# A change to a kernel

A Trainium2 kernel in raw Bass. Each change is traced through the code before it is run; then its result is given, and at the end why.

## The inputs

From the reference program:

~~~python
D_MODEL = 2048
BATCH = 1
SEQ = 256
DEPTH = 1
CHUNK = 64
D_MIX = D_MODEL
D_LRU = D_MIX // 2
N_LRU_HEADS = 8
LRU_HEAD_DIM = D_LRU // N_LRU_HEADS
D_SC = D_MIX - D_LRU
N_SC_GROUPS = 16
SC_GROUP_DIM = D_SC // N_SC_GROUPS
LRU_CONV_W = 4
SC_CONV_W = 3
RG_C = 8.0
D_FF = 5632
EPS = 1e-6
D_IN = 2 * D_LRU + 3 * D_SC
kernel_name = "hybrid_rglru_shortconv_macaron_block"
_drawn_inputs = setup_inputs
def setup_inputs(seed: int = 0) -> dict:
    key = jax.random.key(seed)
    ks = jax.random.split(key, 32)
    f32 = jnp.float32
    def nrm(k, shape, fan_in):
        return jax.random.normal(k, shape, f32) * (fan_in ** -0.5)
    def gain(k, shape):
        return 1.0 + 0.05 * jax.random.normal(k, shape, f32)
    L = DEPTH
    u = jax.random.uniform(ks[20], (L, D_LRU), f32, 0.9, 0.999)
    a0 = u ** (1.0 / RG_C)
    lam = jnp.log(a0) - jnp.log1p(-a0)
    return {
        "x": jax.random.normal(ks[0], (BATCH, SEQ, D_MODEL), f32),
        "ffn1_pre_g": gain(ks[1], (L, D_MODEL)),
        "ffn1_w_gate": nrm(ks[2], (L, D_MODEL, D_FF), D_MODEL),
        "ffn1_w_up": nrm(ks[3], (L, D_MODEL, D_FF), D_MODEL),
        "ffn1_w_down": nrm(ks[4], (L, D_FF, D_MODEL), D_FF),
        "ffn1_post_g": gain(ks[5], (L, D_MODEL)),
        "mix_pre_g": gain(ks[6], (L, D_MODEL)),
        "w_in": nrm(ks[7], (L, D_MODEL, D_IN), D_MODEL),
        "lru_conv_w": nrm(ks[8], (L, LRU_CONV_W, D_LRU), LRU_CONV_W),
        "lru_conv_b": 0.01 * jax.random.normal(ks[9], (L, D_LRU), f32),
        "lru_w_r": nrm(ks[10], (L, N_LRU_HEADS, LRU_HEAD_DIM, LRU_HEAD_DIM), LRU_HEAD_DIM),
        "lru_b_r": 0.01 * jax.random.normal(ks[11], (L, N_LRU_HEADS, LRU_HEAD_DIM), f32),
        "lru_w_i": nrm(ks[12], (L, N_LRU_HEADS, LRU_HEAD_DIM, LRU_HEAD_DIM), LRU_HEAD_DIM),
        "lru_b_i": 0.01 * jax.random.normal(ks[13], (L, N_LRU_HEADS, LRU_HEAD_DIM), f32),
        "lru_lambda": lam,
        "sc_conv_w": nrm(ks[14], (L, SC_CONV_W, D_SC), SC_CONV_W),
        "w_out": nrm(ks[15], (L, D_MIX, D_MODEL), D_MIX),
        "mix_post_g": gain(ks[16], (L, D_MODEL)),
        "ffn2_pre_g": gain(ks[17], (L, D_MODEL)),
        "ffn2_w_gate": nrm(ks[18], (L, D_MODEL, D_FF), D_MODEL),
        "ffn2_w_up": nrm(ks[19], (L, D_MODEL, D_FF), D_MODEL),
        "ffn2_w_down": nrm(ks[21], (L, D_FF, D_MODEL), D_FF),
        "ffn2_post_g": gain(ks[22], (L, D_MODEL)),
    }
def setup_inputs(seed=0):
    import zlib
    import numpy as np
    out = dict(_drawn_inputs(seed))
    spreads = {}
    factors = {'lru_conv_b': 3.309, 'lru_b_r': 64.0, 'lru_b_i': 52.549, 'ffn2_post_g': 3.577}
    for name, (base, spread) in spreads.items():
        noise = np.random.default_rng([zlib.crc32(name.encode()), seed]).standard_normal(out[name].shape)
        drawn = base * np.exp(spread * noise) if base else spread * noise
        out[name] = __import__('jax').numpy.asarray(drawn.astype(out[name].dtype))
    for name, factor in factors.items():
        out[name] = (out[name] * factor).astype(out[name].dtype)
    return out
~~~

## The kernel

This version passes the check below. Parts that the changes do not touch are left out, as marked.

~~~python
import concourse.bass as bass
from concourse import mybir
from contextlib import ExitStack
import math
P = 128
TOK = 2
W = 512
GK = 2
SLOTS = 4
EPS = 1e-6
def hybrid_block_kernel(nc, x, f1_pre, f1_wg, f1_wu, f1_wd, f1_post, mix_pre, w_in, conv_w, conv_b,
                        w_r, b_r, w_i, b_i, lam, sc_w, w_out, mix_post, f2_pre, f2_wg, f2_wu, f2_wd,
# ... lines 13 to 21 left out
    T = TOK * P
    KD, KF = D // P, F // P
# ... lines 24 to 27 left out
    GP, GF = KD // GK, KF // GK
# ... lines 29 to 37 left out
    before, uses, last_use, count = [], [], [None] * SLOTS, [0] * SLOTS
# ... lines 39 to 108 left out
    with ctx:
        def sb(name, shape, dt=f32):
            return ctx.enter_context(nc.sbuf_tensor(name, shape, dt))
        def sem(name):
            return ctx.enter_context(nc.semaphore(name))
        ring_at = (nc.sbuf_base + 31) // 32 * 32
        raw = sb("raw", [P, SLOTS, GK, W])
        w_hi = sb("w_hi", [P, SLOTS, GK, W], f32r)
        w_lo = sb("w_lo", [P, SLOTS, GK, W], f32r)
# ... lines 118 to 149 left out
        hT_hi, hT_lo, o = hT_all[:, 0], hT_all[:, 1], o // 2
        hT32, _ = at("hT32", [P, KF, T], o)
        xf, o = at("xf", [P, n_forms, 2, P], 0, f32r)
        xf32, _ = at("xf32", [P, n_forms, 2, P], 0)
        x32, _ = at("x32", [P, KD, T], o)
        tsum, _ = at("tsum", [P, 2, 3, W], o)
# ... lines 156 to 160 left out
        ring = 4 * SLOTS * GK * W
# ... lines 162 to 175 left out
        d_raw = [over(f"d_raw{n}", [P, 4, W], f32, a) for n, (a, _) in enumerate(d_places)]
        d_lo = [over(f"d_lo{n}", [P, 4, W], f32r, a) for n, (a, _) in enumerate(d_places)]
        d_hi = [over(f"d_hi{n}", [P, 4, W], f32r, a) for n, (_, a) in enumerate(d_places)]
# ... lines 179 to 188 left out
        def ds_before(g):
            return DS[DS.index(g) - 1]
        def kept(c):
            return (hid, hid_x)[c]
        def unit(ring_of, p):
            return ring_of[p % 4 // 2][:, p % 2]
        def half(q):
            return (act_g, act_x) if q[1] % 2 == 0 else (hid, hid_x)
        def product(q, b):
            return half(q)[b // 2][:, b % 2]
        o = 4 * KD * T
        pad = TAPS_A - 1
        xc, o = at("xc", [P, MC, T], o)
        rr, o = at("rr", [P, MC, T], o)
        ii, o = at("ii", [P, MC, T], o)
        gl0, o = at("gl0", [P, MC, T], o)
        gl1, o = at("gl1", [P, MC, T], o)
        xpad, o = at("xpad", [P, MC, pad + T], o)
        assert o <= 4 * KF * T
        o = 4 * KF * T + 4 * KD * T
        aa, o = at("aa", [P, MC, T], o)
        bb, o = at("bb", [P, MC, T], o)
        cc, o = at("cc", [P, MC, T], o)
        yc, o = at("yc", [P, MC, T], o)
        yy, o = at("yy", [P, MC, T], o)
        w_ri, o = at("w_ri", [P, 2, HEADS, P], o)
        gl = (gl0, gl1)
        ps = ctx.enter_context(nc.psum_tensor("ps", [P, 8 * W], f32))
        XP, HD = 4, 6
        def bank(n, width=W, start=0):
            if isinstance(n, int):
                return ps[:, n * W + start:n * W + start + width]
            return ps[:, ds(n * W + start, width)]
        def columns(n, width=W):
            return slice(n * width, n * width + width) if isinstance(n, int) else ds(n * width, width)
        def part(t):
            return slice(t * P, t * P + P)
        raw_full = [sem(f"raw_full{s}") for s in range(SLOTS)]
        hi_ready = sem("hi_ready")
        lo_ready = sem("lo_ready")
        w_used = sem("w_used")
        tok0_done = sem("tok0_done")
        x_in = [sem(f"x_in{k}") for k in range(TOK * NC)]
        table_in = sem("table_in")
        small_a_in, small_b_in = sem("small_a_in"), sem("small_b_in")
        heads_in, gpost_in = sem("heads_in"), sem("gpost_in")
        pool_set = sem("pool_set")
        pads_set = sem("pads_set")
        small_xp = sem("small_xp")
        cst_ready = sem("cst_ready")
        sq_done = sem("sq_done")
        fg_done = sem("fg_done")
        tot_post = sem("tot_post")
        eps_set = sem("eps_set")
        rstd_post = sem("rstd_post")
        resid_new = sem("resid_new")
        blk_xp = sem("blk_xp")
        blk_hi = sem("blk_hi")
        blk_lo = sem("blk_lo")
        blk_sq = sem("blk_sq")
        tot_pre, mean_pre = sem("tot_pre"), sem("mean_pre")
        rstd_pre = sem("rstd_pre")
        silu_done = sem("silu_done")
        hid_done = sem("hid_done")
        hid_xp = sem("hid_xp")
        hT_hi_done = sem("hT_hi_done")
        hT_lo_done = sem("hT_lo_done")
        z_out = sem("z_out")
        z_xp = sem("z_xp")
        z_taken = sem("z_taken")
        step = sem("step")
        lam_neg = sem("lam_neg")
        lam_sig = sem("lam_sig")
        xc_ready = sem("xc_ready")
        head_mm = sem("head_mm")
        head_sig = sem("head_sig")
        tanh_done = sem("tanh_done")
        a_done = sem("a_done")
        sqrt_done = sem("sqrt_done")
        y_ready = sem("y_ready")
# ... lines 269 to 274 stand in the diff
        pair_used = sem("pair_used")
        unit_hi, unit_lo = sem("unit_hi"), sem("unit_lo")
        unit_used = sem("unit_used")
        sums_done = sem("sums_done")
        t_hi_done, t_lo_done = sem("t_hi_done"), sem("t_lo_done")
        bank_done = sem("bank_done")
        m1_out = sem("m1_out")
        evac = sem("evac")
        act_ready = sem("act_ready")
        pair_hid = sem("pair_hid")
        hT_out = sem("hT_out")
        x32_done = sem("x32_done")
        form_sum, form_hi, form_lo = sem("form_sum"), sem("form_hi"), sem("form_lo")
        resid_kept, resid_back = sem("resid_kept"), sem("resid_back")
        d_full = [sem(f"d_full{n}") for n in range(4)]
        d_hi_done, d_lo_done, d_used = sem("d_hi_done"), sem("d_lo_done"), sem("d_used")
        d_sums = sem("d_sums")
        d_b12 = [sem(f"d_b12_{n}") for n in range(2)]
        d_pair = [sem(f"d_pair{n}") for n in range(2)]
        d_u1 = sem("d_u1")
        dsum_hi_done, dsum_lo_done = sem("dsum_hi_done"), sem("dsum_lo_done")
        d_form, d_form_hi, d_form_lo = sem("d_form"), sem("d_form_hi"), sem("d_form_lo")
        n1_done, n1_out = sem("n1_done"), sem("n1_out")
        n6_done, n7_done = sem("n6_done"), sem("n7_done")
        rest_ready = sem("rest_ready")
        rest_added = sem("rest_added")
        kept_out = sem("kept_out")
        pair_done = sem("pair_done")
        def seven(q, p):
            return p in SEVEN[q[1]]
        def d_loaded(f, p):
            loads = [32 if g in DS else 16 for g in range(p % 4, NU, 4)]
            return f * sum(loads) + sum(loads[:p // 4 + 1])
        def pair_sem(f, g):
            return (ds_count(f, g) - 1) % 2
        def d_pair_sum(f, g):
            n = (ND - NF_D) * f + DS.index(g)
            return d_pair[n % 2], 16 * (n // 2 + 1)
        def u1_by_dve(f, g):
            return g >= GF and g in DS
        def u1_count(f, g):
            return NF_D * f + DS.index(g) - (ND - NF_D) + 1
        def d_pairs(f, g):
            return 16 * ((ds_count(f, g) - 1) // 2 + 1)
        def d_count(f, p):
            return NU * f + p + 1
        def ds_count(f, p):
            return ND * f + DS.index(p) + 1
        def unit_count(f, q, p):
            return lin(q, GP, UNITS * f + p + 1)
        def turns(q, a, b):
            it, c = q
            return b if isinstance(it, int) else it * a + b
        def seven_place(q, p):
            return first_seven[q[1]] + SEVEN[q[1]].index(p)
        def seven_count(f, q, p):
            return turns(q, turn_sevens, NS * f + seven_place(q, p) + 1)
        def sums_count(f, q, p, back=0):
            return turns(q, 2 * turn_sevens, 2 * (NS * f + seven_place(q, p) + 1) - back)
        def seven_sem(q, p):
            return seven_place(q, p) % 2
        def pair_count(f, q, p):
            units = [p in SEVEN[c] for c in range(HALVES)]
            return turns(q, 16 * sum(units[1:1 + TURN]), 16 * (sum(units) * f + sum(units[:q[1] + 1])))
        def raw_loads(c, p):
            return [32 if r in SEVEN[c] else 16 for r in range(p % 4, p + 1, 4)]
        def raw_count(f, q, p):
            halves = [sum(raw_loads(c, p % 4 + 4)) for c in range(HALVES)]
            return turns(q, sum(halves[1:1 + TURN]),
                         sum(halves) * f + sum(halves[:q[1]]) + sum(raw_loads(q[1], p)))
        def two_back(f, q, p):
            n = seven_place(q, p) - 2
            c = max(c for c in range(HALVES) if first_seven[c] <= n)
            return unit_count(f, (q[0], c), SEVEN[c][n - first_seven[c]])
        BLOCKS = [(0, 0), (0, 1), (1, 0), (1, 1), (0, 2), (0, 3), (1, 2), (1, 3)]
        NBLK = len(BLOCKS)
        CONV_W, CONV_B, B_R, B_I, LAM, SC_W = (
            3 * KD + HEADS * n for n in (0, TAPS_A, TAPS_A + 1, TAPS_A + 2, TAPS_A + 3, TAPS_A + 4))
        HI_FIRST = ("split:0 hi:0 split:1 hi:1 split:2 split:3 hi:2 hi:3 split:4 hi:4 split:5 hi:5 "
                    "split:6 split:7 hi:6 hi:7")
# ... lines 355 to 376 left out
        def _(sync):
# ... lines 378 to 395 left out
            def load_chunk(pl, w, c, js):
                for j in js:
                    load(pl, j, w[:, GK * j:GK * j + GK, columns(c)])
            def ffn(f):
# ... lines 400 to 418 left out
                for g in range(NU):
# ... lines 420 to 426 left out
                    k, b = GK * KK[g], d_raw[d_place(g)]
# ... lines 428 to 433 left out
                    else:
                        sync.dma_start(b.rearrange("p (k n) c -> p k (n c)", k=GK),
                                       w_down[:, k:k + GK, first:first + 2 * W]).then_inc(d_full[g % 4], 16)
                pl = Place(down)
                for j in range(2 * SLOTS):
                    if j < SLOTS:
                        if j % 2 == 0:
                            sync.wait_ge(d_used, d_count(f, NU - 4 + j // 2))
                        sync.dma_start(raw[:, pl.slot(j)], w_down[:, GK * j:GK * j + GK, columns(2)]
                                       ).then_inc(raw_full[pl.slot(j)], 16)
                    else:
                        load(pl, j, w_down[:, GK * (j - SLOTS):GK * (j - SLOTS) + GK, columns(3)])
# ... lines 446 to 450 left out
            def load_half(f, w, q):
                it, c = q
                for p in range(GP):
# ... lines 454 to 466 left out
                    if seven(q, p):
# ... lines 468 to 472 left out
                        sync.dma_start(raw_u[:, B12], w[:, GK * p + 1, cols(1, 1)]).then_inc(pair_raw[p], 16)
                    if q[1] or p >= 4:
                        sync.wait_ge(unit_used, unit_count(f, q, p - 4))
                    if seven(q, p):
                        sync.dma_start(raw_u[:, B21:B22 + 1].rearrange("p n c -> p (n c)"),
                                       w[:, GK * p, cols(0, 2)]).then_inc(unit_raw[p % 4], 16)
                        sync.dma_start(raw_u[:, B11], w[:, GK * p + 1, cols(0, 1)]).then_inc(unit_raw[p % 4], 16)
                    else:
                        sync.dma_start(raw_u.rearrange("p (k n) c -> p k (n c)", k=GK),
                                       w[:, GK * p:GK * p + GK, cols(0, 2)]).then_inc(unit_raw[p % 4], 16)
# ... lines 483 to 505 left out
        def _(pool):
# ... lines 507 to 528 left out
            def forms(f):
                for k, (t, c) in enumerate(BLOCKS):
                    pool.wait_ge(blk_lo, NBLK * 2 * f + k + 1)
                    tiles = slice(MC * c, MC * c + MC)
                    pool.tensor_tensor(x32[:, tiles, part(t)], xT_hi[:, tiles, part(t)].bitcast(f32),
                                       xT_lo[:, tiles, part(t)].bitcast(f32), ALU.add).then_inc(x32_done, 1)
# ... lines 535 to 537 left out
                def tile(p, k, t):
                    return x32[:, 2 * p + k:KD:4, part(t)]
                base = NF * f
                pool.tensor_tensor(form("D1", 0), tile(0, 1, 0), tile(0, 1, 1), ALU.subtract).then_inc(form_sum, 1)
                pool.tensor_tensor(xf32[:, FORM[0, "D2"], 1], x32[:, 0, part(0)], x32[:, 0, part(1)], ALU.subtract
# ... lines 543 to 554 left out
                pool.tensor_tensor(one("S1"), x32[:, 7, part(1)], x32[:, 6, part(1)], ALU.add).then_inc(form_sum, 1)
                pool.wait_ge(form_sum, base + 8)
                pool.tensor_tensor(one("S2"), one("S1"), x32[:, 7, part(0)], ALU.subtract).then_inc(form_sum, 1)
                pool.wait_ge(form_sum, base + 9)
                pool.tensor_tensor(one("S4"), x32[:, 6, part(0)], one("S2"), ALU.subtract).then_inc(form_sum, 1)
            def pair_sum(f, q, p):
                first = W + 2 * W * (q // 2)
                pool.wait_ge(pair_raw[p], pair_count(f, (0, q), p))
                pool.dma_start(unit(u_raw, p)[:, B12], ffn_w[f][q % 2][:, GK * p + 1, first:first + W],
# ... lines 564 to 569 left out
            def down_pairs(f):
                for g in DS:
# ... lines 572 to 575 left out
                    pool.dma_start(d_raw[d_place(g)][:, B12], ffn_w[f][2][:, GK * KK[g] + 1, first:first + W],
# ... lines 577 to 592 left out
        def _(act):
# ... lines 594 to 616 left out
            def block_hi(r, k):
                t, c = BLOCKS[k]
                act.wait_ge(blk_xp, NBLK * r + k + 1)
                for m in range(MC):
                    f = MC * c + m
                    ins = sc.activation(xT_hi[:, f, part(t)], bank(2 * c + t, P, m * P), ACT.Copy,
# ... lines 623 to 643 left out
            def hidden_copy(f, r, src, first, t):
                act.wait_ge(hid_xp, r)
                tiles = slice(first, first + MC) if isinstance(first, int) else ds(first, MC)
                sc.copy(hT32[:, tiles, part(t)], bank(src).rearrange("p (m q) -> p m q", q=P)).then_inc(hT_out, 1)
# ... lines 648 to 742 left out
            def hidden_hi(f, b):
# ... lines 744 to 746 left out
                sc.copy(hT_hi[:, tiles], hT32[:, tiles]).then_inc(hT_hi_done, 1)
# ... lines 748 to 919 left out
        def _(dve):
# ... lines 921 to 951 left out
            def block_lo(r, k):
                t, c = BLOCKS[k]
                dve.wait_ge(blk_hi, NBLK * r + k + 1)
                for m in range(MC):
                    f = MC * c + m
                    ins = ve.scalar_tensor_tensor(out=xT_lo[:, f, part(t)], in0=bank(2 * c + t, P, m * P),
                                                  scalar=cst[:, r * KD + f:r * KD + f + 1],
                                                  in1=xT_hi[:, f, part(t)].bitcast(f32),
# ... lines 960 to 994 left out
            def hidden_lo(f, b):
# ... lines 996 to 999 left out
                ve.tensor_tensor(hT_lo[:, tiles], hT32[:, tiles], hT_hi[:, tiles].bitcast(f32), ALU.subtract
# ... lines 1001 to 1184 left out
            def down_form(f, n, late=False):
                units = D_FORMS[late]
                def tile(k, t):
                    first = GK * (SLOTS + 2 * units.start) + k
                    return hT32[:, first:first + 2 * GK * (units.stop - units.start - 1) + 1:2 * GK, part(t)]
# ... lines 1190 to 1295 left out
                    src = xpad[:, m, first_col + k:first_col + k + T]
                    wk = cst[:, weights + HEADS * k:weights + HEADS * k + 1]
                    if k == 0 and bias is not None:
                        ins = ve.tensor_scalar(dst[:, m], src, wk, bias, ALU.mult, ALU.add)
                    elif k == 0:
                        ins = ve.tensor_scalar(dst[:, m], src, wk, None, ALU.mult)
                    else:
                        ins = ve.scalar_tensor_tensor(out=dst[:, m], in0=src, scalar=wk, in1=dst[:, m],
                                                      op0=ALU.mult, op1=ALU.add)
                    if k == taps - 1 and done is not None:
                        ins.then_inc(done, 1)
                    else:
                        chain(ins)
            def lru_conv(jc, m):
                hd = jc * MC + m
                dve.wait_ge(z_taken, 2 * Z.index(("lru", jc)) + 2)
                if jc:
                    dve.wait_ge(head_mm, MC * jc)
                conv(xc, m, 0, TAPS_A, CONV_W + hd, cst[:, CONV_B + hd:CONV_B + hd + 1], xc_ready)
            def lru(jc, what):
                if what == "ix":
                    dve.wait_ge(head_sig, jc * MC + MC)
                    chain(ve.tensor_tensor(ii[:], ii[:], xc[:], ALU.mult))
                elif what == "b":
                    dve.wait_ge(sqrt_done, jc + 1)
                    chain(ve.scalar_tensor_tensor(out=bb[:], in0=aa[:], scalar=1.0, in1=bb[:],
                                                  op0=ALU.add, op1=ALU.mult))
                    chain(ve.tensor_tensor(bb[:], bb[:], ii[:], ALU.mult))
                elif what[0] == "s":
                    for m in (int(what[1]), int(what[1]) + 1):
                        chain(ve.tensor_tensor_scan(out=yc[:, m], data0=aa[:, m], data1=bb[:, m], initial=0.0,
                                                    op0=ALU.mult, op1=ALU.add))
                else:
                    if jc:
                        dve.wait_ge(y_lo, jc)
                    ve.tensor_tensor(yy[:], yc[:], gl[jc][:], ALU.mult).then_inc(y_ready, 1)
            def z_take(q):
                kind, jc = Z[q]
                if kind not in ("x", "b"):
                    return
                dve.wait_ge(z_xp, q + 1)
                if kind == "x":
                    dve.wait_ge(z_taken, 2 * q)
                elif kind == "b":
                    dve.wait_ge(y_lo, 2 + jc)
                for h in range(2):
                    src = bank(XP + h).rearrange("p (m q) -> p m q", q=T)
                    dst = slice(2 * h, 2 * h + 2)
                    if kind == "x":
                        ve.tensor_tensor(xpad[:, dst, pad:], src, cc[:, dst], ALU.mult).then_inc(z_taken, 1)
                    else:
                        ve.tensor_tensor(yy[:, dst], src, yc[:, dst], ALU.mult).then_inc(z_taken, 1)
                if kind == "b":
                    dve.wait_ge(z_taken, 2 * q + 2)
                    dve.sem_inc(y_ready, 1)
            def short_conv(jc, m):
                ft = jc * MC + m
                dve.wait_ge(z_taken, 2 * Z.index(("x", jc)) + 2)
                dve.wait_ge(y_ready, 2 + jc)
                conv(yc, m, pad + 1 - TAPS_B, TAPS_B, SC_W + ft, None)
            LRU_CONV = {(Z.index(("lru", jc)) + 2, 1 + m): (jc, m) for jc in range(JC) for m in range(MC)}
            LRU = {(5, 0): (0, "ix"),
                   (5, 7): (0, "b"), (6, 0): (0, "s0"), (6, 1): (0, "s2"), (6, 2): (0, "y"),
                   (7, 0): (1, "ix"),
                   (7, 3): (1, "b"), (7, 4): (1, "s0"), (7, 5): (1, "s2"), (7, 6): (1, "y")}
            SHORT = {(7, 7): ((0, 0),), (8, 0): ((0, 1),), (8, 1): ((0, 2),), (8, 2): ((0, 3),),
                     (NZ, 0): ((1, 0),), (NZ, 1): ((1, 1),), (NZ, 2): ((1, 2),), (NZ, 3): ((1, 3),)}
            def mixer_steps(q, j):
                if (q, j) == (1, 4):
                    pre_norm(1)
                if (q, j) in Z_TAKE:
                    z_take(Z_TAKE[q, j])
                if (q, j) in LRU:
                    lru(*LRU[q, j])
                if (q, j) in LRU_CONV:
                    lru_conv(*LRU_CONV[q, j])
                for jc, m in SHORT.get((q, j), ()):
                    short_conv(jc, m)
                if (q, j) in Y_PART:
                    n = Y_PART[q, j]
# ... lines 1376 to 1381 stand in the diff
            ffn(0)
            hand_over(1)
            for q in range(1, NZ):
                for j in range(GP):
                    mixer_steps(q, j)
                    split(Place(starts["in"] + GP * q), j)
            for j in range(GP):
                mixer_steps(NZ, j)
                split(Place(starts["out"]), j)
            summed_chunks(1, starts["out"], GP, 5)
            ffn(1)
            for t in range(TOK):
                add_rest(1, t, NC - 1)
                post_norm(2, t)
                gain_bank(2, NC - 1, t)
                for c in range(NC):
                    update(2, NC * t + c, t, c)
        @block.tensor
        def _(pe):
            te = nc.tensor
            def products(pl, j, hi, lo, kt, t, dst, start, stop):
                s = pl.slot(j)
                for k in range(GK):
                    xh, xl = hi[:, kt + k, part(t)], lo[:, kt + k, part(t)]
                    te.matmul(dst, xh, w_hi[:, s, k], start=start and k == 0, stop=False)
                    te.matmul(dst, xh, w_lo[:, s, k], start=False, stop=False)
                    last = te.matmul(dst, xl, w_hi[:, s, k], start=False, stop=stop and k == GK - 1)
                return last
            def group(pl, j, hi, lo, jk, n_groups, banks):
                pe.wait_ge(lo_ready, pl.count(j))
                for t in range(TOK):
                    last = products(pl, j, hi, lo, GK * jk, t, banks[t], jk == 0, jk == n_groups - 1)
                last.then_inc(w_used, 1)
            def last_groups(pl, j0, hi, lo, n_groups, banks, at_group=None, r=None):
                for t in range(TOK):
                    for j in range(j0, n_groups):
                        if r and t == 1 and j == j0 + 2:
                            block_transpose(r, 0)
                        if t == 0:
                            if at_group:
                                at_group(j)
                            pe.wait_ge(lo_ready, pl.count(j))
                        last = products(pl, j, hi, lo, GK * j, t, banks[t], j == 0, j == n_groups - 1)
                        if t == TOK - 1:
# ... lines 1426 to 1431 stand in the diff
                    pe.wait_ge(resid_new, NBLK * (r - 1) + k + 1)
                else:
                    pe.wait_ge(x_in[k], 16)
                for m in range(MC):
                    last = te.transpose(bank(2 * c + t, P, m * P), resid[:, t, c * W + m * P:c * W + m * P + P],
                                        ident[:])
                last.then_inc(blk_xp, 1)
            def first_chunk(r):
                pl = Place(starts[PHASE[r]])
                def mm(k, h):
                    t, c = BLOCKS[k]
                    j = 2 * c + h
                    pe.wait_ge(lo_ready, pl.count(j))
                    pe.wait_ge(blk_lo, NBLK * r + k + 1)
                    last = products(pl, j, xT_hi, xT_lo, GK * j, t, bank(t), j == 0, j == GP - 1)
# ... lines 1447 to 1454 stand in the diff
                mm(1, 0)
                block_transpose(r, 3)
                mm(1, 1)
                for k in range(2, NBLK):
                    mm(k, 0)
                    if k + 2 < NBLK:
                        block_transpose(r, k + 2)
                    mm(k, 1)
            def summed_chunks(g0, n_groups, r):
                def chunk(pl, n, r=None):
                    banks = (bank(n * 2), bank(n * 2 + 1))
                    for j in range(n_groups - 4):
                        group(pl, j, hT_hi, hT_lo, j, n_groups, banks)
                    last_groups(pl, n_groups - 4, hT_hi, hT_lo, n_groups, banks, r=r)
                with pe.Fori(0, NC - 2) as it:
                    chunk(Place(g0 + n_groups, it, n_groups), it + 1)
                chunk(Place(g0 + (NC - 1) * n_groups), NC - 1, r)
            def hidden_transpose(f, t):
                pe.wait_ge(hid_done, TOK * (f + 1))
                if t:
                    pe.wait_ge(hT_out, ROUNDS * f + t)
                for m in range(MC):
                    last = te.transpose(bank(XB, P, m * P), hid[:, t, m * P:m * P + P], ident[:])
                last.then_inc(hid_xp, 1)
            def pair_transpose(f, q, n, dst):
                t, k = n // 2, n % 2
                pe.wait_ge(pair_hid, lin(q, 1, TOK * PAIRS * f + t - 1))
                if dst == XB:
                    pe.wait_ge(hT_out, lin(q, TOK, ROUNDS * f + n - TOK))
                for m in range(MC):
                    last = te.transpose(bank(dst, P, m * P), half((0, 1))[t][:, k, m * P:m * P + P], ident[:])
                last.then_inc(hid_xp, 1)
            def three(dst, xs, hi, lo, start, stop):
                te.matmul(dst, xs[0], hi, start=start, stop=False)
                te.matmul(dst, xs[0], lo, start=False, stop=False)
                return te.matmul(dst, xs[1], hi, start=False, stop=stop)
            def half_unit(f, q, p):
                c = q[1]
                a12, a22, a11, a21 = ((xT_hi[:, 2 * p + k, part(t)], xT_lo[:, 2 * p + k, part(t)])
                                      for k in range(2) for t in range(2))
                def form(name):
                    n = FORM[p, name]
                    return xf[:, n, 0], xf[:, n, 1]
                def raw_of(b):
                    return unit(u_hi, p)[:, b], unit(u_lo, p)[:, b]
                def plain(m, x1, b1, x2, b2):
                    three(bank(m), x1, *raw_of(b1), c == 0 and p == 0, False)
                    return three(bank(m), x2, *raw_of(b2), False, p == GP - 1)
                pe.wait_ge(unit_lo, unit_count(f, q, p))
                if c == 0 and p < 3:
                    pe.wait_ge(form_lo, NF * f + (2, 4, 7)[p])
                elif c == 1 and p == 3:
                    pe.wait_ge(form_lo, NF * (f + 1))
                if not seven(q, p):
                    end = p == GP - 1
                    last = plain(M3, form("D1"), B12, form("D2"), B22)
                    if end:
                        last.then_inc(bank_done, 1)
                    last = plain(M2, a11, B11, a12, B21)
                    if end:
                        last.then_inc(bank_done, 1)
                    last = plain(M5, a21, B12, a22, B22)
                    if end:
                        last.then_inc(bank_done, 1)
                    last = plain(M4, a21, B11, a22, B21)
                    last.then_inc(unit_used, 1)
                    return
                first, end = p == SEVEN[c][0], p == SEVEN[c][-1]
                emptied = first and c > 0
                done = EVAC * (HALVES * f - 1)
                u = seven_sem(q, p)
                def sum_of(b):
                    return t_hi[u][:, b], t_lo[:, u, b]
                def m1():
                    if emptied:
                        pe.wait_ge(m1_out, lin(q, 1, HALVES * f))
                    last = three(bank(M1), a11, *raw_of(B11), first, end)
                    if end:
                        last.then_inc(bank_done, 1)
                def m5():
# ... lines 1535 to 1571 left out
            def ffn(f):
                up, down = starts[f"up{f + 1}"], starts[f"down{f + 1}"]
                first_chunk(2 * f)
                if f == 0:
                    pe.wait_ge(small_b_in, 16 * 8)
                    te.transpose(bank(7, NB), small_b[:], ident[0:NB, 0:NB]).then_inc(small_xp, 1)
# ... lines 1578 to 1601 left out
            def down_unit(f, g):
                k0, first, last_of_pair = GK * KK[g], g in (0, GF), g == GF - 1
                a12, a22, a11, a21 = ((hT_hi[:, k0 + k, part(t)], hT_lo[:, k0 + k, part(t)])
                                      for k in range(GK) for t in range(TOK))
                b21, b22, b11, b12 = ((d_hi[d_place(g)][:, b], d_lo[d_place(g)][:, b]) for b in (B21, B22, B11, B12))
                def plain(n, x1, b1, x2, b2):
                    three(d_bank(g, n), x1, *b1, first, False)
                    last = three(d_bank(g, n), x2, *b2, False, last_of_pair)
                    if last_of_pair:
                        last.then_inc(pair_done, 1)
                    return last
                pe.wait_ge(d_lo_done, d_count(f, g))
                if g not in DS:
                    plain(N2, a11, b11, a12, b21)
                    plain(N4, a21, b11, a22, b21)
                    plain(N3, a11, b12, a12, b22)
                    three(d_bank(g, N8), a21, *b12, first, False)
                    last = three(d_bank(g, N8), a22, *b22, False, last_of_pair)
                    last.then_inc(d_used, 1)
                    return
                first, end = g in (DS[0], GF + 3), g in (DS[ND - NF_D - 1], DS[-1])
                def form(n):
                    m = (KK[g] - SLOTS) // 2
                    return xg[:, m, n, 0], xg[:, m, n, 1]
                def sum_of(b):
                    return dsum_hi[:, b], dsum_lo[:, b]
                if g == DS[0]:
                    pe.wait_ge(hT_out, ROUNDS * (f + 1))
                    pe.wait_ge(d_form_lo, 8 * f + 4)
                elif g == DS[ND - NF_D - 1]:
                    pe.wait_ge(d_form_lo, 8 * f + 8)
                elif first:
                    pe.wait_ge(fg_done, TOK * NC * 2 * f + 2 * TOK)
                last = three(d_bank(g, N1), a11, *b11, first, end)
                if end and g > GF:
                    last.then_inc(n1_done, 1)
                three(d_bank(g, N2), a12, *b21, False, False)
                three(d_bank(g, N3), form(S4), *b22, False, False)
                three(d_bank(g, N5), form(S1), *b12, first, end)
                pe.wait_ge(dsum_lo_done, ds_count(f, g))
                last = three(d_bank(g, N6), form(S2), *sum_of(U2), first, end)
                if end:
                    last.then_inc(n6_done, 1)
                last = three(d_bank(g, N7), form(D1), *sum_of(V3), first, end)
                if end:
                    last.then_inc(n7_done, 1)
                three(d_bank(g, N4), a22, *sum_of(V4), False, False).then_inc(d_used, 1)
            def down_last(f, pl, r):
                for j in range(SLOTS):
                    pe.wait_ge(lo_ready, pl.count(j))
                    for t in range(TOK):
                        last = products(pl, j, hT_hi, hT_lo, GK * j, t, bank((N2, N4)[t]), False, j == SLOTS - 1)
                    last.then_inc(w_used, 1)
                for t in range(TOK):
                    for j in range(SLOTS, 2 * SLOTS):
                        if r and t == 1 and j == SLOTS + 3:
                            block_transpose(r, 0)
                        if t == 0:
                            pe.wait_ge(lo_ready, pl.count(j))
                        last = products(pl, j, hT_hi, hT_lo, GK * (j - SLOTS), t, bank((N3, N8)[t]), False,
                                        j == 2 * SLOTS - 1)
                        if t == TOK - 1:
                            last.then_inc(w_used, 1)
                    if t == 0:
                        last.then_inc(tok0_done, 1)
            def z_transpose(q):
                pe.wait_ge(z_out, TOK * (q + 1))
                if q:
                    pe.wait_ge(z_taken, 2 * q)
                for t in range(TOK):
                    for m in range(MC):
                        last = te.transpose(bank(XP + m // 2, P, (m % 2) * T + t * P),
                                            hid[:, t, m * P:m * P + P], ident[:])
                last.then_inc(z_xp, 1)
            def head_products(jc, ms):
                for m in ms:
                    hd = jc * MC + m
                    pe.wait_ge(xc_ready, hd + 1)
                    pe.wait_ge(heads_in, 32)
                    if hd >= 2:
                        pe.wait_ge(head_sig, hd - 1)
                    for n in range(2):
                        last = te.matmul(bank(HD + m % 2, T, n * T), w_ri[:, n, hd], xc[:, m],
                                         start=True, stop=True)
# ... lines 1686 to 1691 stand in the diff
            pe.wait_ge(cst_ready, 1)
            ffn(0)
            first_chunk(1)
            for q in range(1, NZ):
                pl = Place(starts["in"] + GP * q)
                if q > 1:
                    pe.wait_ge(z_out, TOK * (q - 1))
                for j in range(GP):
                    group(pl, j, xT_hi, xT_lo, j, GP, (bank(2 * (q % 2)), bank(2 * (q % 2) + 1)))
                    if j == (4 if q == 1 else 3):
                        z_transpose(q - 1)
                    if (q, j) in HEADS_AT:
                        head_products(*HEADS_AT[q, j])
            pl = Place(starts["out"])
            pe.wait_ge(z_out, TOK * (NZ - 1))
            for j in range(4):
                if j % 2 == 0:
                    pe.wait_ge(y_lo, j // 2 + 1)
                group(pl, j, hT_hi, hT_lo, j, GP, (bank(0), bank(1)))
                if j == 1:
                    z_transpose(NZ - 1)
            def y_part(j):
                if j % 2 == 0:
                    pe.wait_ge(y_lo, j // 2 + 1)
            last_groups(pl, 4, hT_hi, hT_lo, GP, (bank(0), bank(1)), y_part)
            pe.wait_ge(head_sig, HEADS)
            summed_chunks(starts["out"], GP, 2)
            ffn(1)
_INS = ["x", "ffn1_pre_g", "ffn1_w_gate", "ffn1_w_up", "ffn1_w_down", "ffn1_post_g", "mix_pre_g", "w_in",
        "lru_conv_w", "lru_conv_b", "lru_w_r", "lru_b_r", "lru_w_i", "lru_b_i", "lru_lambda", "sc_conv_w",
        "w_out", "mix_post_g", "ffn2_pre_g", "ffn2_w_gate", "ffn2_w_up", "ffn2_w_down", "ffn2_post_g"]
def kernel(**inputs):
    import numpy as _np
    import concourse.bacc as _bacc
    from concourse import mybir as _mybir
    from concourse.bass_utils import run_bass_kernel_spmd as _run
    nc = _bacc.Bacc("TRN2", target_bir_lowering=False, num_devices=1)
    arrays, args = {}, []
    for name in _INS:
        a = _np.ascontiguousarray(inputs[name])
        arrays[f"in_{name}"] = a
        args.append(nc.dram_tensor(f"in_{name}", a.shape, _mybir.dt.from_np(a.dtype), kind="ExternalInput").ap())
    shape = tuple(inputs["x"].shape)
    args.append(nc.dram_tensor("out_0", shape, _mybir.dt.float32, kind="ExternalOutput").ap())
    hybrid_block_kernel(nc, *args)
    r = _run(nc, [arrays], core_ids=[0])
    return r.results[0]["out_0"]
~~~

## The check

Each version is built for the chip and then run in the instruction-level simulator with its race detector on. The run must end, and the outputs must be finite and agree with the reference within bounds. A version can fail by a data race, a semaphore race, a deadlock, NaN or inf, wrong values, a read of memory that it has not written, or a refusal by the build. The simulator fills memory that was never written with NaN and refuses most reads of bytes that still belong to an earlier tile.

## Change 1, to the kernel above

~~~diff
--- before.py
+++ after.py
@@ -269,6 +269,7 @@
         y_hi = sem("y_hi")
         y_lo = sem("y_lo")
         stored = sem("stored")
+        idle_set = sem("idle_set")
         unit_raw = [sem(f"unit_raw{n}") for n in range(4)]
         pair_raw = {p: sem(f"pair_raw{p}") for p in SEVEN[1]}
         unit_sum = {p: sem(f"unit_sum{p}") for p in SEVEN[1]}
@@ -1376,6 +1377,7 @@
                     dve.wait_ge(y_hi, n + 1)
                     ve.tensor_tensor(hT_lo[:, MC * n:MC * n + MC, :], yy[:],
                                      hT_hi[:, MC * n:MC * n + MC, :].bitcast(f32), ALU.subtract).then_inc(y_lo, 1)
+            ve.memset(hT32[:, 0:GK, :], 0.0).then_inc(idle_set, 1)
             dve.wait_ge(small_xp, 1)
             ve.tensor_copy(cst[:, 0:KD], bank(6, KD)).then_inc(cst_ready, 1)
             dve.wait_ge(cst_ready, 1)
@@ -1426,6 +1428,10 @@
                             last.then_inc(w_used, 1)
                     if t == 0:
                         last.then_inc(tok0_done, 1)
+            def idle_products(n):
+                for _ in range(n):
+                    te.matmul(bank(7), hT_lo[:, 0, part(0)], hT_lo[:, 0:GK, :].rearrange("p k n -> p (k n)"),
+                              start=True, stop=True)
             def block_transpose(r, k):
                 t, c = BLOCKS[k]
                 if r:
@@ -1447,8 +1453,11 @@
                     if t == TOK - 1:
                         last.then_inc(w_used, 1)
                 if not r:
+                    idle_products(6)
                     block_transpose(r, 0)
                 block_transpose(r, 1)
+                if not r:
+                    idle_products(5)
                 mm(0, 0)
                 mm(0, 1)
                 block_transpose(r, 2)
@@ -1686,6 +1695,8 @@
                     last.then_inc(head_mm, 1)
             HEADS_AT = {(Z.index(("lru", jc)) + dq, j): (jc, ms) for jc in range(JC)
                         for dq, j, ms in ((2, 6, (0, 1)), (3, 1, (2, 3)))}
+            pe.wait_ge(idle_set, 1)
+            idle_products(5)
             pe.wait_ge(pool_set, 3)
             pe.wait_ge(small_a_in, 16)
             te.transpose(bank(6, KD), small_a[:], ident[0:KD, 0:KD]).then_inc(small_xp, 1)
~~~

### Trace

1. The diff in order.
 - `idle_set` is a new semaphore.
 - DVE gets `ve.memset(hT32[:, 0:GK, :], 0.0)` ahead of its `small_xp` wait, adding 1 to `idle_set`.
 - `idle_products(n)` is new: n matmuls from `hT_lo` tiles 0 and 1 into bank 7.
 - `first_chunk(0)` gets 6 of them before `block_transpose(r, 0)` and 5 after `block_transpose(r, 1)`.
 - PE's start gets `wait_ge(idle_set, 1)` and 5 more.

2. Do the matmuls read the bytes that the memset writes? `hT_hi, hT_lo, o = hT_all[:, 0], hT_all[:, 1], o // 2` precedes `at("hT32", [P, KF, T], o)`. KF = 5632/128 = 44 and T = 256, so one half is 4·44·256 = 45056 bytes. With `hT_all` at 0, as `assert o <= 4 * KF * T` suggests, its end is 90112 and o//2 = 45056, which is the start of `hT_lo`. The memset covers tiles 0 and 1, bytes 45056 to 47104, in every partition. The moving operand is tiles 0 and 1; the stationary operand is the first 128 columns of tile 0. All of that is zeroed. `hidden_lo` subtracting `hT_hi` from `hT32` into `hT_lo` fits the same alias. NaN does not arise here.

3. Are the operands legal? GK·T = 2·256 = 512 columns, `rearrange("p k n -> p (k n)")` is contiguous, and `bank(7)` is 512 fp32, or 2 KiB. By the Trainium skill's PSUM page one matmul output must stay within one bank; bank 7 is filled exactly. Both inputs are f32r, like `xh` and `w_hi` in `products`. The bytes come from an fp32 memset through another tensor name, whereas elsewhere f32r data is written under an f32r name. Could the builder object to that? `hT_lo` itself has an f32r writer, and zero is exact in either form. The printed lines give no refusal; a small doubt remains.

4. Does `idle_set` reach 1? It has one increment and one wait. The memset stands before DVE's first printed wait and depends on nothing, so PE proceeds. No cycle follows.

5. Bank 7 at the start. `block_transpose` writes bank `2 * c + t`: block 0 (0,0) goes to 0, block 1 (0,1) to 2, block 7 (1,3) to 7. The small transposes use bank 6, then bank 7 for `small_b`, after `first_chunk`. Does ACT or DVE read bank 7 while an idle product writes it? `block_hi` for block 7 waits for `blk_xp` 8, which PE raises long after the last idle product. The tensor-engine page states that matmuls start and complete in program order, so that increment covers them. DVE's `bank(6, KD)` copy is in another bank. Every product has `start=True, stop=True` and none is open across another group in bank 7. Left-out ACT lines could use bank 7 as scratch, but nothing printed does.

6. Who overwrites bytes 45056 to 47104 while the products read? `hidden_copy` waits on `hid_xp`, later in PE's order. `hidden_lo` is later still. `aa` begins at 61440, and `xpad` ends below 45056. The question is `x32`: it begins after `xf`, at 1024·n_forms, and is 16384 bytes long. The value of n_forms is in left-out lines. Suppose about 31: `x32` would run from 31744 to 48128, and tiles 13 to 15 would touch the zeroed bytes.

7. Testing that case: Pool writes `x32` per block after `blk_lo` k+1. Tiles 12 to 15 belong to c = 3, blocks 5 and 7, whose `blk_lo` follows `blk_xp` 6 or 8. PE transposes block 5 only inside the `range(2, NBLK)` loop, after the last five idle products. Only blocks 0 and 1, tiles 0 to 7 of token part 0, can be released before those products finish; tile 7 would reach byte 45056 only with 36 or more forms. `tsum`, after `x32`, holds weight sums that need later data. For the plausible count the overwrite is ordered behind the reads.

8. The memset against the same later writers: memset, `idle_set`, PE, `blk_xp` or `hid_xp` forms a chain to each. No initial load is seen at that address.

9. Results: bank 7 receives zeros that nobody reads; later users begin with a transpose or `start=True`, as `head_products` does. No semaphore count of the old code changes, as the idle products carry no increment.

10. Forecast: the riskiest new access is the read of `hT_lo` tiles 0 and 1 beside early Pool writes, closed by `blk_xp` following the products in PE order. The f32r provenance and hidden ACT lines leave a modest doubt. A pass is expected.

Verdict before the run: it passes the check (chance of passing: 84 in 100).

### Result

The version read memory that it had not written, or went out of bounds.

~~~text
RuntimeError: Attempt to read data for sbuf tensor hT_all_49 (id: 29) accessed memory that's potentially conflicting with
  - hT32_50 (line 148, 
~~~

## Trying a fix

The message, cut after "line 148, ", refuses a read of `hT_all_49` (id 29) because its bytes conflict with `hT32_50`; line 148 belongs to `hT32_50`. Among the added lines, `idle_products` reads tiles 0 and 1 through `hT_lo`, a view of `hT_all`. The added `ve.memset(hT32[:, 0:GK, :], 0.0)` wrote the same bytes, 45056 to 47104, under the separate tensor `hT32`. Equal addresses do not transfer ownership, so `idle_set` orders a read that is still refused. That memset set the fault off. A repair must write the zeros through `hT_lo` before PE reads. A DVE copy from `hT32` into `hT_lo` does so in f32r, as `hidden_lo` does in place; it needs a wait after the memset. All three calls share this operand, so this one place mends them.

~~~diff
--- before.py
+++ after.py
@@ -1379,4 +1379,6 @@
                                      hT_hi[:, MC * n:MC * n + MC, :].bitcast(f32), ALU.subtract).then_inc(y_lo, 1)
             ve.memset(hT32[:, 0:GK, :], 0.0).then_inc(idle_set, 1)
+            dve.wait_ge(idle_set, 1)
+            ve.tensor_copy(hT_lo[:, 0:GK, :], hT32[:, 0:GK, :]).then_inc(idle_set, 1)
             dve.wait_ge(small_xp, 1)
             ve.tensor_copy(cst[:, 0:KD], bank(6, KD)).then_inc(cst_ready, 1)
@@ -1696,5 +1698,5 @@
             HEADS_AT = {(Z.index(("lru", jc)) + dq, j): (jc, ms) for jc in range(JC)
                         for dq, j, ms in ((2, 6, (0, 1)), (3, 1, (2, 3)))}
-            pe.wait_ge(idle_set, 1)
+            pe.wait_ge(idle_set, 2)
             idle_products(5)
             pe.wait_ge(pool_set, 3)
~~~

The copy is the last writer of both tiles and writes them through `hT_all` in f32r, so the idle reads should be accepted. DVE waits for count 1 before copying and PE waits for count 2, so no cycle arises. The exact in-place overlap matches `hidden_lo`. The remaining risk is an early write to these bytes or a use of bank 7 in left-out lines that the refusal hid; a pass is likelier. Chance of passing: 83 in 100.

The patched version passed the check.

The run confirms the repair as a whole; no chip ran it. The patch only quiets the check: the same zeros reach the same bytes, last written through `hT_lo`. Nothing of the change is given up, but PE's start now waits for one more DVE wait and a copy. The try's "bytes 45056 to 47104" assumes step 2's unprinted placement of `hT_all` at 0. Its "must write the zeros through `hT_lo`" is too strong: products that read the zeros through a view of `hT32` would meet the same rule, though no run tried that.

## Why change 1 failed

The rule given with the check decides: most reads of bytes that still belong to an earlier tile are refused, however well ordered, and this matmul's read was one of them. Before the change, the printed writers of `hT_lo`, in `hidden_lo` and `mixer_steps`, wrote through the name that PE reads.

A chip has no tensor names. The zeros would be read after an ordered write. By the printed code only the checker objects.

The trace in hindsight. Step 2 is where the trace went wrong. It worked out that `hT32` starts at `hT_lo` and took equal addresses as enough; its "NaN does not arise here" holds for the values, but the refusal is not about values. It never asked under which name the bytes were written. Step 3 noticed "an fp32 memset through another tensor name" but tested only the builder's view of f32r, then leaned on `hT_lo` having "an f32r writer"; the printed writers run long after the first idle product.

The printed code showed the pattern: `hidden_lo` reads `hT32` and writes `hT_lo`. The patched version applies it to the zeros with a DVE copy.

Step 9's "No semaphore count of the old code changes" holds. Step 6 left the place of `x32` to a supposed n_forms of 31, and step 8's "No initial load is seen at that address" can speak only for the printed lines; neither bears on this message. Step 6 also miscounted: with 31 forms tile 15 of `x32` begins at byte 47104, where the zeroed bytes end, so only tiles 13 and 14 would touch them. Step 7 has two slips of its own: tile 7 begins at 1024·(n_forms + 7), so it reaches byte 45056 only with 37 or more forms, not 36, and `tsum` is placed at the same `o` as `x32`, not after it. The closing step named this very read as the riskiest access, but for the Pool writes beside it and not for the name under which its bytes were written.

To carry over. When a new write feeds a read through an overlaid SBUF tensor, check that the last write before that read goes through the tensor being read or a view of it; for most reads, equal addresses and a semaphore do not satisfy this checker.
